# A change to a kernel

A Trainium2 kernel in Tile. Each change is traced through the code before it is run; then its result is given, and at the end why.

## The inputs

From the reference program:

~~~python
D_MODEL = 1024
BATCH = 1
SEQ = 512
DEPTH = 2
PLE_DIM = 256
Q_BLOCK = 128
RNN_WIDTH = 512
RNN_BLOCKS = 8
CONV_WIDTH = 4
LRU_C = 8.0
DSA_HEADS = 8
DSA_HEAD_DIM = 64
IDX_HEADS = 4
IDX_DIM = 64
DSA_TOPK_MAX = 256
MLA_HEADS = 16
MLA_Q_LORA = 512
MLA_KV_LORA = 256
MLA_NOPE = 64
MLA_ROPE = 32
MLA_V = 64
ROPE_BASE = 10000.0
D_FF = 4 * D_MODEL
DN_ALPHA = (2 * DEPTH) ** 0.25
DN_BETA = (8 * DEPTH) ** -0.25
LN_EPS = 1e-5
RMS_EPS = 1e-6
N_EVEN = (DEPTH + 1) // 2
N_ODD = DEPTH // 2
EVEN_SPLITS = (RNN_WIDTH, RNN_WIDTH, DSA_HEADS * DSA_HEAD_DIM, DSA_HEAD_DIM, DSA_HEAD_DIM,
               IDX_HEADS * IDX_DIM, IDX_DIM, IDX_HEADS)
EVEN_IN = sum(EVEN_SPLITS)
EVEN_MIX = RNN_WIDTH + DSA_HEADS * DSA_HEAD_DIM
MLA_DOWN = MLA_Q_LORA + MLA_KV_LORA + MLA_ROPE
MLA_MIX = MLA_HEADS * MLA_V
CTX_LEN = 256
GRID_W = 64
BLOCK = 128
WINDOW = 128
EPS = 1e-6
N_MOD = 6
D_FF_2 = 4 * D_MODEL
A_HEADS = 4
A_HEAD_DIM = D_MODEL // 8
A_WIDTH = A_HEADS * A_HEAD_DIM
B_HEADS = 8
def setup_inputs(seed=0):
    out = dict(first_inputs(seed))
    for name, value in second_inputs(seed + 1).items():
        if name != "x":
            out[name + "_2"] = value
    return out
def setup_inputs(seed=0):
    import zlib
    import numpy as np
    out = dict(_drawn_inputs(seed))
    spreads = {}
    factors = {'hy_conv_b': 6.707,
     'hy_ga_b': 8.0,
     'hy_gx_b': 8.0,
     'mla_q_norm': 8.0,
     'mla_kv_norm': 8.0,
     'norm1_g_2': 3.348,
     'mlstm_norm_g_2': 8.0,
     'swa_q_norm_g_2': 8.0,
     'swa_k_norm_g_2': 8.0,
     'swa_sink_2': 8.0,
     'c_q_norm_g_2': 8.0,
     'c_k_norm_g_2': 8.0}
    for name, (base, spread) in spreads.items():
        noise = np.random.default_rng([zlib.crc32(name.encode()), seed]).standard_normal(out[name].shape)
        drawn = base * np.exp(spread * noise) if base else spread * noise
        out[name] = __import__('jax').numpy.asarray(drawn.astype(out[name].dtype))
    for name, factor in factors.items():
        out[name] = (out[name] * factor).astype(out[name].dtype)
    return out
~~~

## The kernel

This version passes the check below. Parts that the changes do not touch are left out, as marked.

~~~python
import math
from contextlib import ExitStack, contextmanager
import concourse.bass as bass
import concourse.tile as tile
from concourse import mybir
from concourse._compat import with_exitstack
F32 = mybir.dt.float32
F32R = mybir.dt.float32r
BF = mybir.dt.bfloat16
AF = mybir.ActivationFunctionType
ALU = mybir.AluOpType
PSUM = bass.MemoryType.PSUM
P = 128
D = 1024
S = 512
NT = 4
# ... lines 17 to 21 left out
class Net:
    def __init__(self, ctx, tc, a):
        self.tc, self.nc, self.a = tc, tc.nc, a
# ... lines 25 to 36 stand in the diff
    def const(self, shape, dt=F32, name="c"):
        return self.cp.tile(shape, dt, name=self.nm(name))
    def raw(self, shape):
        return self.rawp.tile(shape, F32, tag="raw", name=self.nm("raw"))
    def wt(self, shape):
        return self.wtp.tile(shape, F32R, tag="wt", name=self.nm("wt"))
    def xrow(self):
        return self.xp.tile([P, D], F32, tag="x", name=self.nm("x"))
    def act(self, shape, dt=F32R):
        return self.actp.tile(list(shape), dt, tag="act", name=self.nm("act"))
    def sm(self, shape, dt=F32, tag="s", bufs=8):
        return self.smp.tile(list(shape), dt, tag=tag, name=self.nm("sm"), bufs=bufs)
    def ps(self, tag, shape=(P, 512)):
        pool, bufs = self.pst[tag]
        return pool.tile(list(shape), F32, tag=tag, name=self.nm(tag), bufs=bufs)
    @contextmanager
    def psum(self, **bufs):
        old = dict(self.pst)
        with self.tc.tile_pool(name=self.nm("ps"), bufs=1, space=PSUM) as p:
# ... lines 56 to 64 stand in the diff
    def split(self, hi, lo, src, scale=None):
        nc = self.nc
        if scale is None:
            nc.scalar.copy(hi, src)
            nc.vector.tensor_tensor(lo, src, hi.bitcast(F32), op=ALU.subtract)
# ... lines 70 to 85 stand in the diff
            self.nc.tensor.matmul(ps, lhsT=l, rhs=r, start=(i == 0), stop=(i == len(seq) - 1))
    def kview(self, w):
        return w.rearrange("(k p) n -> p k n", p=P)
    def bcast(self, t, vec):
        self.nc.sync.dma_start(t, bass.AP(tensor=vec.tensor, offset=vec.offset, ap=[[0, P], [1, vec.shape[0]]]))
        return t
    def new_xT(self, T=S, nk=8):
        return [[self.act([P, 4, T]) for _ in range(nk // 4)] for _ in range(2)]
    def xk(self, xT, k):
        return xT[0][k // 4][:, k % 4, :], xT[1][k // 4][:, k % 4, :]
    def to_T(self, row, xT, t, nk=8, c0=0):
        nc = self.nc
        for g in range(nk // 4):
            ps = self.ps("tp", [P, 4, P])
# ... lines 100 to 107 left out
    def layer_norm(self, row, g, b):
        nc = self.nc
        st = self.sm([P, 2, 6], tag="st", bufs=4)
# ... lines 111 to 114 left out
        rs = self.sm([P, 1])
        self.rsqrt(rs, mv[:, 1:2], 1.0, 1e-5)
# ... lines 117 to 143 stand in the diff
        nh = DFF // 512
        def up(c):
            hid = [self.act([P, 4, T]) for _ in range(2)]
            def ev(base):
                def f(i, ps):
                    r = tmp("r", [P, T], 2)
                    nc.scalar.activation(r, ps, AF.Relu)
                    nc.scalar.activation(hid[0][:, base + i, :], r, AF.Square)
                    q = tmp("q", [P, T], 2)
                    nc.vector.tensor_tensor(q, r, r, op=ALU.mult)
                    nc.vector.tensor_tensor(hid[1][:, base + i, :], q, hid[0][:, base + i, :].bitcast(F32), op=ALU.subtract)
                return f
            for s in range(2):
                c0 = c * 512 + s * 256
                self.lin_fm([w1v[:, :, c0:c0 + 256]], xT, T, ev(2 * s))
# ... lines 159 to 169 stand in the diff
            hid = up(c)
            if prev is not None:
                down(c - 1, prev)
            prev = hid
# ... lines 174 to 182 stand in the diff
    def setup(self):
        nc, a = self.nc, self.a
        self.ident = self.const([P, P], name="ident")
        nc.sync.dma_start(self.ident, a["c_ident"])
# ... lines 187 to 191 left out
        nc.vector.tensor_copy(self.identb, self.ident)
        nc.vector.tensor_copy(self.trib, self.tri)
# ... lines 194 to 199 stand in the diff
            rows.append(r)
        for i in range(2):
            xT = self.new_xT()
            for t in range(NT):
                self.to_T(rows[t], xT, t)
            if i == 0:
                mixT = self.hybrid(xT)
                w_out = a["hy_w_out"][0]
            else:
                mixT = self.mla(xT)
                w_out = a["mla_w_out"][0]
            with self.scope("post") as tmp:
                self.post(i, rows, mixT, w_out, tmp)
        return rows
# ... lines 214 to 220 stand in the diff
            nc.vector.scalar_tensor_tensor(z, z, ALPHA, ps, op0=ALU.mult, op1=ALU.add)
            if h == 1:
# ... lines 223 to 233 stand in the diff
        g2, b2 = (self.bcast(tmp(n[-1], [P, D]), a[n][i]) for n in ("ln2_g", "ln2_b"))
        def acc(h, t, ps, c):
            z = rows[t][:, h * 512:(h + 1) * 512]
            nc.vector.tensor_tensor(z, z, ps, op=ALU.add)
# ... lines 238 to 262 stand in the diff
        w = lambda c0, c1: wv[:, :, c0:c1]
        mixT = [[None, None], [None, None]]
        with self.scope("hy") as base:
            kk = base("kk")
            v = base("v", [P, NT, 64])
            iw = base("iw", [P, NT, 4])
            with self.scope("idx") as tmp:
# ... lines 270 to 272 left out
                def ev(i, ps):
                    nc.scalar.copy(ikk[0:64, :], ps[0:64])
                    nc.vector.tensor_copy(ikk[64:128, :], ps[0:64])
                    nc.scalar.copy(iwT, ps[64:68])
                self.lin_fm([w(1920, 1988)], xT, S, ev, tiles=[(0, 68)])
                pw = self.ps("tp", [P, NT, 4])
# ... lines 279 to 285 left out
                def ev(i, ps):
                    nc.scalar.copy(kk[0:64, :], ps[0:64])
                    nc.vector.tensor_copy(kk[64:128, :], ps[0:64])
                    nc.scalar.copy(vT, ps[64:128])
                self.lin_fm([w(1536, 1664)], xT, S, ev)
                pv = self.ps("tp", [P, NT, 64])
# ... lines 292 to 309 left out
    def select(self, t, iq, ikk, iw, base, tmp):
        nc = self.nc
        W = (t + 1) * P
        sc = tmp("sc", bufs=2)[:, :W]
        for h in range(4):
# ... lines 315 to 318 left out
            if h == 0:
                nc.vector.tensor_scalar(sc, ps[:, :W], 0.0, iw[:, t, 0:1], op0=ALU.max, op1=ALU.mult)
            else:
                r = tmp("r")
# ... lines 323 to 328 stand in the diff
            nc.vector.match_replace(sc, m8, sc, SENT)
        d = self.dm(t, base)
        nc.vector.tensor_scalar(sc, sc, 0.5 * SENT, BIG, op0=ALU.is_gt, op1=ALU.mult)
        nc.vector.tensor_tensor(d[:, :W], d[:, :W], sc, op=ALU.add)
# ... lines 333 to 339 left out
    def dsa(self, t, q, kk, v, d, mixT, tmp):
        nc = self.nc
        W = (t + 1) * P
        pt = [tmp(f"pt{e}", [P, NT, 4, P]) for e in range(2)]
        for h in range(8):
# ... lines 345 to 349 left out
            nc.scalar.activation(dh[:, :W], d[:, :W], AF.Copy, scale=2.0 ** -(h + 1))
            mn = self.sm([P, 1])
            nl = tmp("nl", bufs=3)
            nc.vector.tensor_tensor_reduce(out=nl[:, :W], in0=ps[:, :W], in1=dh[:, :W], scale=1.0, scalar=3e38,
                                           op0=ALU.add, op1=ALU.min, accum_out=mn)
            self.softmax_neg(nl[:, :W], nl[:, :W], mn)
            pp = self.ps("tp", [P, NT, P])
# ... lines 357 to 362 stand in the diff
                nc.tensor.matmul(po[par * 64:par * 64 + 64], lhsT=v[:, kb, :], rhs=pt[par][:, kb],
                                 start=(kb == 0), stop=(kb == t))
        sl = slice(t * P, (t + 1) * P)
        self.split(mixT[0][1][:, :, sl], mixT[1][1][:, :, sl], po)
    def rg_lru(self, w, xT, mixT, tmp):
        nc, a = self.nc, self.a
        pr = tmp("pr", [32, P])
# ... lines 370 to 372 left out
        pp = self.ps("tp", [P, 32])
# ... lines 374 to 390 left out
        for c in range(2):
            def ev(i, ps):
                f = 2 * c + i
                xr, y = un[:, f, :], xc[:, f, :]
                nc.scalar.copy(xr, ps)
                nc.vector.tensor_scalar(y, xr, pm[:, 12 + f:13 + f], pm[:, 16 + f:17 + f], op0=ALU.mult, op1=ALU.add)
                for j in range(3):
                    d = 3 - j
                    nc.vector.scalar_tensor_tensor(y[:, d:], xr[:, :S - d], pm[:, 4 * j + f:4 * j + f + 1], y[:, d:],
                                                   op0=ALU.mult, op1=ALU.add)
            self.lin_fm([w(c * 256, c * 256 + 256)], xT, S, ev)
        for f in range(4):
            pa, px = self.ps("mm"), self.ps("mm")
            nc.tensor.matmul(pa, lhsT=bd[0][:, f, :], rhs=xc[:, f, :], start=True, stop=True)
            nc.tensor.matmul(px, lhsT=bd[1][:, f, :], rhs=xc[:, f, :], start=True, stop=True)
            r, t, q = tmp("r"), tmp("t"), tmp("q")
            nc.scalar.activation(r, pa, AF.Tanh, scale=0.5, bias=hb[:, f:f + 1])
# ... lines 408 to 413 stand in the diff
            nc.vector.scalar_tensor_tensor(xc[:, f, :], r, 1.0, xc[:, f, :], op0=ALU.add, op1=ALU.mult)
        for f in range(4):
            nc.scalar.activation(un[:, f, :], un[:, f, :], AF.Sqrt, scale=-0.25)
# ... lines 417 to 419 left out
        for c in range(2):
            def ev(i, ps):
                f = 2 * c + i
                y, u = tmp("r"), tmp("q")
                nc.scalar.copy(y, ps)
                nc.scalar.activation(u, ps, AF.Square)
                nc.vector.tensor_scalar(u, u, 0.044715, 1.0, op0=ALU.mult, op1=ALU.add)
                nc.vector.tensor_tensor(u, u, y, op=ALU.mult)
                nc.scalar.activation(u, u, AF.Tanh, scale=GELU_C)
                nc.vector.scalar_tensor_tensor(u, u, 1.0, y, op0=ALU.add, op1=ALU.mult)
                nc.vector.scalar_tensor_tensor(av[:, f, :], u, 0.5, xc[:, f, :], op0=ALU.mult, op1=ALU.mult)
# ... lines 431 to 440 left out
        nc.scalar.activation(e, e, AF.Exp, scale=-1.0)
# ... lines 442 to 452 left out
    def mla(self, xT):
        nc, a = self.nc, self.a
        with self.scope("mla") as base:
            cqT = self.new_xT(nk=4)
            ck = self.act([P, 2, 2, S])
            ckT = (ck[:, 0], ck[:, 1])
            krT = base("krT", [32, S])
            with self.scope("down") as tmp:
                self.mla_down(xT, cqT, ckT, krT, tmp)
            ukv, uq = self.kview(a["mla_w_ukv"]), self.kview(a["mla_w_uq"])
            mixT = self.new_xT()
            with self.scope("att") as tmp:
                rc, sw = tmp("rc", [P, 2, S]), tmp("sw", [P, P])
# ... lines 466 to 472 stand in the diff
        return mixT
    def mla_down(self, xT, cqT, ckT, krT, tmp):
        nc, a = self.nc, self.a
        gn = tmp("gn", [P, 768])
        self.bcast(gn[:, 0:512], a["mla_q_norm"][0])
        self.bcast(gn[:, 512:768], a["mla_kv_norm"][0])
        cs = tmp("cs", [P, NT, 32])
        nc.gpsimd.dma_start(cs, a["c_mcs"].rearrange("t p c -> p t c"))
        def ev(h, t, ps):
            ms, rs = self.sm([P, 1]), self.sm([P, 1])
            n = 512 if h == 0 else 256
            y = tmp("y", bufs=3)
            nc.scalar.activation(y[:, :n], ps[:, :n], AF.Square, accum_out=ms)
            self.rsqrt(rs, ms, 1.0 / n, 1e-6)
            nc.vector.scalar_tensor_tensor(y[:, :n], ps[:, :n], rs[:, 0:1], gn[:, 512 * h:512 * h + n],
                                           op0=ALU.mult, op1=ALU.mult)
            if h == 0:
                self.to_T(y, cqT, t, nk=4)
                return
            kx, tm = self.sm([P, 32], tag="kx"), self.sm([P, 32], tag="kx")
            nc.vector.tensor_copy(kx, ps[:, 256:288])
            o1, o2 = y[:, 256:272], y[:, 272:288]
            co, si = cs[:, t, 0:16], cs[:, t, 16:32]
            nc.vector.tensor_tensor(o1, kx[:, 0:16], co, op=ALU.mult)
            nc.vector.tensor_tensor(tm[:, 0:16], kx[:, 16:32], si, op=ALU.mult)
            nc.vector.tensor_tensor(o1, o1, tm[:, 0:16], op=ALU.subtract)
            nc.vector.tensor_tensor(o2, kx[:, 16:32], co, op=ALU.mult)
            nc.vector.tensor_tensor(tm[:, 16:32], kx[:, 0:16], si, op=ALU.mult)
            nc.vector.tensor_tensor(o2, o2, tm[:, 16:32], op=ALU.add)
            pt = self.ps("tp", [P, 3, P])
            sl = slice(t * P, (t + 1) * P)
            for j in range(2):
                nc.tensor.transpose(pt[:, j, :], y[:, j * P:(j + 1) * P], self.ident)
            nc.tensor.transpose(pt[0:32, 2, :], y[:, 256:288], self.ident)
            self.split(ckT[0][:, :, sl], ckT[1][:, :, sl], pt[:, 0:2, :])
            nc.scalar.copy(krT[:, sl], pt[0:32, 2, :])
        self.lin_tm(a["mla_w_down"][0], xT, NT, ev, cols=((0, 512), (512, 800)))
# ... lines 510 to 522 stand in the diff
            if i < 2:
                for e in range(2):
                    nc.scalar.activation(q[i][0:64, e, :], ps[e * 64:e * 64 + 64], AF.Copy, scale=sc)
                return
            qr, q2 = base("qr"), base("q2")
            nc.scalar.activation(qr, ps, AF.Copy, scale=sc)
            p2 = self.ps("mm")
            nc.tensor.matmul(p2, lhsT=sw, rhs=qr, start=True, stop=True)
            nc.vector.tensor_tensor(q2, p2, rc[:, 1, :], op=ALU.mult)
            nc.vector.tensor_tensor(qr, qr, rc[:, 0, :], op=ALU.mult)
            for j in range(4):
                nc.vector.tensor_tensor(q[j // 2][64:96, j % 2, :], qr[32 * j:32 * j + 32], q2[32 * j:32 * j + 32],
                                        op=ALU.add)
        self.lin_fm([uq[:, :, g * 384:(g + 1) * 384]], cqT, S, ev)
# ... lines 537 to 548 stand in the diff
            for e in range(2):
                ps = self.ps("s")
                nc.tensor.matmul(ps[:, :W], lhsT=q[0:96, e, t * P:W], rhs=kk[0:96, e, :W], start=True, stop=False)
                nc.tensor.matmul(ps[:, t * P:W], lhsT=self.identb, rhs=self.trib, start=False, stop=True)
                mn, nl = self.sm([P, 1]), tmp("nl", bufs=3)
                nc.vector.tensor_reduce(mn, ps[:, :W], axis=mybir.AxisListType.X, op=ALU.min)
                self.softmax_neg(nl[:, :W], ps[:, :W], mn)
                pp = self.ps("tp", [P, NT, P])
                for kb in range(t + 1):
                    nc.tensor.transpose(pp[:, kb, :], nl[:, kb * P:(kb + 1) * P], self.ident)
                pt = tmp("pt", [P, NT, P], 3)
                nc.scalar.copy(pt[:, :t + 1, :], pp[:, :t + 1, :])
                pts.append(pt)
            for kb in range(t + 1):
                for e in range(2):
# ... lines 564 to 616 stand in the diff
        return t
    def modulate(self, rows, mod, v, i, xT, tmp):
        nc = self.nc
        sh, g = self.mod_row(tmp("sh", [P, D]), mod, v, i), self.mod_row(tmp("g", [P, D]), mod, v, i + 1)
        for t, r in enumerate(rows):
            h = tmp("h", [P, D], 2)
# ... lines 623 to 628 left out
    def gated_out(self, rows, w, mixT, mod, v, tmp):
        nc = self.nc
        gt = self.mod_row(tmp("gate", [P, D]), mod, v, 2)
        def ev(h, t, ps):
            sl = slice(h * 512, (h + 1) * 512)
            y = tmp("y", bufs=2)
            nc.vector.tensor_tensor(y, ps, gt[:, sl], op=ALU.mult)
            nc.vector.tensor_tensor(rows[t][:, sl], rows[t][:, sl], y, op=ALU.add)
        self.lin_tm(w, mixT, len(rows), ev)
    def gated_mlp(self, l, rows, mod, v):
        nc, a = self.nc, self.a
        n = len(rows)
        hT = self.new_xT(T=n * P)
        with self.scope("mod") as tmp:
            self.modulate(rows, mod, v, 3, hT, tmp)
        with self.scope("mlp") as tmp:
            gt = self.mod_row(tmp("gate", [P, D]), mod, v, 5)
            ys = [tmp("ys", [P, D], n) for _ in range(n)]
            def acc(h, t, ps, c):
                sl = slice(h * 512, (h + 1) * 512)
                y = ys[t][:, sl]
                if c == 0:
                    nc.scalar.copy(y, ps)
                else:
                    nc.vector.tensor_tensor(y, y, ps, op=ALU.add)
                if c == DFF // 512 - 1:
                    nc.vector.tensor_tensor(y, y, gt[:, sl], op=ALU.mult)
                    nc.vector.tensor_tensor(rows[t][:, sl], rows[t][:, sl], y, op=ALU.add)
# ... lines 657 to 665 stand in the diff
                    for t in range(2):
                        r = cx("c", [P, D], 2)
                        nc.sync.dma_start(r, a["ctx_2"][0, t * P:(t + 1) * P, :])
                        crow.append(r)
                    st = self.ab_layer(crow, mods[0], 1, None, keep)
                    self.gated_mlp(0, crow, mods[0], 1)
                    kv = self.c_keys_ctx(crow, mods[1], keep)
# ... lines 673 to 676 left out
    def ab_layer(self, rows, mod, v, st, keep):
        nc, a = self.nc, self.a
        n = len(rows)
        T = n * P
        ctx = st is None
        hT = self.new_xT(T=T)
        with self.scope("mod") as tmp:
            self.modulate(rows, mod, v, 0, hT, tmp)
        wv = self.kview(a["ab_w_in_2"][0])
        halves = lambda c0, c1: [[wv[:, g:g + 4, x:y] for x, y in zip(c0, c1)] for g in (0, 4)]
# ... lines 687 to 690 left out
        k0 = 0 if ctx else 2
        qbT, og = self.act([P, 4, T], F32), self.act([P, n, 512], F32)
        if True:
            with self.scope("ml") as ml:
# ... lines 695 to 697 left out
                with self.scope("qkv") as tmp:
# ... lines 699 to 702 left out
                    self.bcast(gbias, a["ab_gate_b_2"][0])
                    rope = None
# ... lines 705 to 711 stand in the diff
                                       rope and rope[:, t], tmp)
                        pt = self.ps("tp", [P, P])
                        nc.tensor.transpose(pt, y, self.ident)
# ... lines 715 to 721 stand in the diff
                        for j in range(4):
                            nc.tensor.transpose(pt[:, j, :], y[:, j].rearrange("p k d -> p (k d)"), self.ident)
# ... lines 724 to 735 stand in the diff
                qaT, kaT = self.act([P, 4, T], F32), self.act([P, 4, T], F32)
                for c in range(2):
                    self.lin_fm([wv[:, :, c * 256:c * 256 + 256]], hT, T,
                                lambda i, ps: nc.scalar.copy(qaT[:, 2 * c + i, :], ps))
                for c in range(2):
                    def ev_ka(i, ps):
                        f = 2 * c + i
                        nc.scalar.activation(kaT[:, f, :], ps, AF.Copy, scale=128 ** -0.5)
                        pt = self.ps("tp", [P, n, P])
                        for t in range(n):
                            nc.tensor.transpose(pt[:, t, :], kaT[:, f, t * P:(t + 1) * P], self.ident)
                        nc.scalar.copy(ktok[:, :, f * P:(f + 1) * P], pt)
                    self.lin_fm([wv[:, :, 512 + c * 256:768 + c * 256]], hT, T, ev_ka)
                mixT = self.new_xT(T=T)
                with self.scope("rec") as tmp, self.psum(qk=1, mb=1, ab=2):
                    self.mlstm(qaT, kaT, ktok, va, og, tk, n, st, ctx, mixT, tmp)
            with self.scope("swa") as tmp, self.psum(s2=2):
                self.swa(qbT, st, n, ctx, mixT, tmp)
# ... lines 754 to 771 stand in the diff
        sq, ms, rs = tmp("sq", bufs=2)[:, :n], self.sm([P, nh], tag="ms"), self.sm([P, nh], tag="ms")
        v = lambda x: x.rearrange("p (h d) -> p h d", d=d)
# ... lines 774 to 776 left out
        y = tmp("ny", bufs=2)[:, :n]
        nc.vector.tensor_tensor(v(y), v(ps), rs[:, :, None].to_broadcast([P, nh, d]), op=ALU.mult)
        gb = g[:, None, :].to_broadcast([P, nh, d])
        split = lambda x: x if len(out.shape) == 3 else x.rearrange("p (k j) d -> p k j d", k=2)
# ... lines 781 to 791 left out
        nc.vector.tensor_tensor(out, split(v(y)), split(v(z)), op=ALU.add)
    def gates(self, gt, n, st, ml):
        nc, a = self.nc, self.a
        T = n * P
        keep = {"g": ml("g_f", [P, n, 5, 36]), "b": ml("g_b", [P, n, 5, 4]), "cw": ml("cw", [P, 8, n])}
        with self.scope("gates") as tmp:
# ... lines 798 to 813 left out
                ps = self.ps("mm", [36, T])
# ... lines 815 to 825 left out
            for c in range(n):
                sl = slice(c * P, (c + 1) * P)
# ... lines 828 to 831 left out
            for c in range(n):
                sl = slice(c * P, (c + 1) * P)
# ... lines 834 to 839 left out
            for c in range(n):
                sl = slice(c * P, (c + 1) * P)
# ... lines 842 to 850 left out
            pc = self.ps("tp", [P, 8, n])
# ... lines 852 to 854 left out
                pt = self.ps("tp", [P, 5, 36])
# ... lines 856 to 858 left out
            pb = self.ps("tp", [P, n, 5, 4])
# ... lines 860 to 867 left out
    def mlstm(self, qaT, kaT, ktok, va, og, tk, n, st, ctx, mixT, tmp):
        nc, a = self.nc, self.a
        T = n * P
# ... lines 871 to 873 left out
        G, M, W, EM, IW = range(5)
        for h in range(4):
            qk = self.ps("qk", [P, T])
            for c in range(n):
                sl = slice(c * P, (c + 1) * P)
# ... lines 879 to 882 left out
            for d in range(2):
# ... lines 884 to 895 left out
                for s in range(n):
                    c = s if d == 0 else n - 1 - s
                    sl = slice(c * P, (c + 1) * P)
# ... lines 899 to 941 left out
            pt = self.ps("tp", [P, n, P])
# ... lines 943 to 945 left out
    def swa(self, qbT, st, n, ctx, mixT, tmp):
# ... lines 947 to 953 left out
        for t in range(n):
            if ctx:
                pieces, m0 = [(0, 256)], 0
            elif t == 0:
                pieces, m0 = [(256, 512), (0, 256)], 384
            else:
# ... lines 960 to 966 stand in the diff
                for j in range(4):
# ... lines 968 to 970 left out
                    for k0, k1 in pieces:
                        while k0 < k1:
                            w = min(k1 - k0, 512 - x % 512)
                            nc.tensor.matmul(ps[:, x:x + w], lhsT=qbT[o, j, t * P:(t + 1) * P], rhs=K[o, k0:k0 + w],
                                             start=True, stop=True)
                            x, k0 = x + w, k0 + w
# ... lines 977 to 986 left out
                for i, k in enumerate(keys):
                    pp = self.ps("tp", [P, 4, P])
# ... lines 989 to 991 left out
                    nc.scalar.copy(pt, pp)
                    nc.tensor.matmul(po[o], lhsT=V[:, k // P, o], rhs=pt, start=(i == 0), stop=(i == len(keys) - 1))
            sl = slice(t * P, (t + 1) * P)
            self.split(mixT[0][1][:, :, sl], mixT[1][1][:, :, sl], po)
    def c_keys(self, rows, hT, tmp, kT, vv, rope):
        nc, a = self.nc, self.a
# ... lines 998 to 1004 stand in the diff
            for j in range(2):
                nc.tensor.transpose(pt[:, j, :], y[:, j * P:(j + 1) * P], self.ident)
            sl = slice(t * P, (t + 1) * P)
            self.split(kT[0][:, :, sl], kT[1][:, :, sl], pt)
            self.split(vv[0][:, t, :], vv[1][:, t, :], ps[:, 256:512])
        self.lin_tmp([[wv[:, g:g + 4, 1024:1536]] for g in (0, 4)], hT, len(rows), ev)
    def c_keys_ctx(self, rows, mod, keep):
        kT = [keep(f"ck{i}", [P, 2, 256], dt=F32R) for i in range(2)]
        vv = [keep(f"cv{i}", [P, 2, 256], dt=F32R) for i in range(2)]
        hT = self.new_xT(T=256)
# ... lines 1015 to 1019 left out
    def c_layer(self, rows, mod, kv):
        nc, a = self.nc, self.a
        hT = self.new_xT()
        with self.scope("mod") as tmp:
            self.modulate(rows, mod, 0, 0, hT, tmp)
        with self.scope("c") as base:
            kl = ([base(f"lk{i}", [P, 2, S], dt=F32R) for i in range(2)],
                  [base(f"lv{i}", [P, NT, 256], dt=F32R) for i in range(2)])
            with self.scope("cq") as tmp:
                rope = tmp("rope", [P, NT, 2, P])
                nc.gpsimd.dma_start(rope, a["c_rope128"])
                self.c_keys(rows, hT, tmp, *kl, rope)
                gq = tmp("gq", [P, P])
                self.bcast(gq, a["c_q_norm_g_2"][0])
                nc.vector.tensor_scalar(gq, gq, -(128 ** -0.5), None, op0=ALU.mult)
# ... lines 1035 to 1041 stand in the diff
                        for j in range(4):
                            nc.tensor.transpose(pt[:, j, :], y[:, j * P:(j + 1) * P], self.ident)
                        sl = slice(t * P, (t + 1) * P)
                        self.split(qT[0][h][:, :, sl], qT[1][h][:, :, sl], pt)
                    self.lin_tmp([[wv[:, g:g + 4, h * 512:(h + 1) * 512]] for g in (0, 4)], hT, NT, ev)
            mixT = self.new_xT()
            with self.scope("cat") as tmp, self.psum(s2=2):
# ... lines 1049 to 1053 left out
    def c_attend(self, t, k, qT, kc, kl, mixT, tmp):
        nc = self.nc
        sl = slice(t * P, (t + 1) * P)
        ps_ = []
        for j in range(4):
            ps = self.ps("s2", [P, 1024])
            qh, ql = qT[0][k][:, j, sl], qT[1][k][:, j, sl]
            for x, kT in ((0, kl[0]), (512, kc[0])):
                self.mm3(ps[:, x:x + kT[0].shape[2]], [(qh, ql, kT[0][:, k, :], kT[1][:, k, :])])
            p, mn = tmp("p", [P, 768], 5), self.sm([P, 1])
# ... lines 1064 to 1070 stand in the diff
                nc.tensor.transpose(pp[:, j, :], ps_[j][:, i * P:(i + 1) * P], self.ident)
            ph, pl = tmp("ph", bufs=2, dt=F32R), tmp("pl", bufs=2, dt=F32R)
            self.split(ph, pl, pp.rearrange("p j q -> p (j q)"))
            vh, vl = (x[:, i % NT, k * P:(k + 1) * P] for x in (kl[1] if i < NT else kc[1]))
            for m, (l, r) in enumerate(((vh, ph), (vh, pl), (vl, ph))):
                nc.tensor.matmul(po, lhsT=l, rhs=r, start=(i == 0 and m == 0), stop=(i == 5 and m == 2))
        self.split(mixT[0][k][:, :, sl], mixT[1][k][:, :, sl], po.rearrange("p (j q) -> p j q", j=4))
# ... lines 1078 to 1139 left out
~~~

## The check

Each version is built for the chip and then run in the instruction-level simulator with its race detector on. The run must end, and the outputs must be finite and agree with the reference within bounds. A version can fail by a data race, a semaphore race, a deadlock, NaN or inf, wrong values, a read of memory that it has not written, or a refusal by the build. The simulator fills memory that was never written with NaN and refuses most reads of bytes that still belong to an earlier tile. Tile gives a tile its slot at its first write; tiles of one tag take their slots in the order in which the code first writes them, while other ready work may be reordered; a deadlock over slots is found when the kernel is built.

## Change 1, to the kernel above

~~~diff
--- before.py
+++ after.py
@@ -25,12 +25,14 @@
         pool = lambda **k: ctx.enter_context(tc.tile_pool(**k))
         self.cp = pool(name="const", bufs=1)
         self.rawp = pool(name="raw", bufs=2)
-        self.wtp = pool(name="wt", bufs=6)
+        self.wtp = pool(name="wt", bufs=11)
         self.xp = pool(name="x", bufs=4)
         self.actp = pool(name="act", bufs=8)
         self.smp = pool(name="sm", bufs=4)
         self.n = 0
         self.pst = {}
+        self.bg = []
+        self.dram = ctx.enter_context(tc.tile_pool(name="dram", bufs=1, space=bass.MemoryType.DRAM))
     def nm(self, s):
         self.n += 1
         return f"{s}_{self.n}"
@@ -56,9 +58,17 @@
             self.pst.update({k: (p, b) for k, b in bufs.items()})
             yield
         self.pst = old
+    def tick(self, n=1):
+        while n > 0 and self.bg:
+            n -= 1
+            if next(self.bg[0], None) is None:
+                self.bg.pop(0)
+    def drain(self):
+        while self.bg:
+            self.tick()
     @contextmanager
-    def scope(self, name):
-        with self.tc.tile_pool(name=self.nm(name), bufs=1) as p:
+    def scope(self, name, side="left"):
+        with self.tc.tile_pool(name=self.nm(name), bufs=1, side=side) as p:
             def tile_(tag, shape=(P, 512), bufs=1, dt=F32):
                 return p.tile(list(shape), dt, tag=tag, name=self.nm(tag), bufs=bufs)
             yield tile_
@@ -70,16 +80,33 @@
         else:
             nc.scalar.activation(hi, src, AF.Copy, scale=scale)
             nc.vector.scalar_tensor_tensor(lo, src, scale, hi.bitcast(F32), op0=ALU.mult, op1=ALU.subtract)
-    def weight(self, pieces):
+    def weight(self, pieces, cuts=()):
         k = pieces[0].shape[1]
         n = sum(p.shape[2] for p in pieces)
-        r, hi, lo = self.raw([P, k, n]), self.wt([P, k, n]), self.wt([P, k, n])
+        r = self.raw([P, k, n])
         c = 0
         for p in pieces:
             self.nc.sync.dma_start(r[:, :, c:c + p.shape[2]], p)
             c += p.shape[2]
-        self.split(hi, lo, r)
-        return hi, lo
+        parts = []
+        if cuts or k * n <= 1024:
+            e = [0, *cuts, n]
+            for c0, c1 in zip(e, e[1:]):
+                parts.append((0, k, c0, c1))
+        else:
+            parts = [(0, k // 2, 0, n), (k // 2, k, 0, n)]
+        held = []
+        for k0, k1, c0, c1 in parts:
+            hi, lo = self.wt([P, k1 - k0, c1 - c0]), self.wt([P, k1 - k0, c1 - c0])
+            self.split(hi, lo, r[:, k0:k1, c0:c1])
+            held.append((k0, k1, c0, c1, hi, lo))
+        def at(kk, x0, x1):
+            for k0, k1, c0, c1, hi, lo in held:
+                if k0 <= kk < k1 and c0 <= x0 and x1 <= c1:
+                    return hi[:, kk - k0, x0 - c0:x1 - c0], lo[:, kk - k0, x0 - c0:x1 - c0]
+            raise IndexError((kk, x0, x1))
+        at.shape = (k, n)
+        return at
     def mm3(self, ps, terms):
         seq = [(a, b) for a, _, b, _ in terms] + [(a, b) for a, _, _, b in terms] + [(a, b) for _, a, b, _ in terms]
         for i, (l, r) in enumerate(seq):
@@ -117,27 +144,29 @@
         nc.vector.scalar_tensor_tensor(row, row, mv[:, 0:1], g, op0=ALU.subtract, op1=ALU.mult)
         nc.vector.scalar_tensor_tensor(row, row, rs[:, 0:1], b, op0=ALU.mult, op1=ALU.add)
     def lin_fm(self, pieces, xT, T, evac, tiles=None):
-        hi, lo = self.weight(pieces)
-        nk = hi.shape[1]
-        n = hi.shape[2]
+        nk, n = pieces[0].shape[1], sum(p.shape[2] for p in pieces)
         tiles = tiles or [(c, P) for c in range(0, n, P)]
-        for i, (c, w) in enumerate(tiles):
+        w = self.weight(pieces, [c for c, _ in tiles[1:] if c % (1024 // nk) == 0])
+        for i, (c, m) in enumerate(tiles):
             ps = self.ps("mm", [P, T])
-            self.mm3(ps[:w], [(hi[:, k, c:c + w], lo[:, k, c:c + w], *self.xk(xT, k)) for k in range(nk)])
+            self.mm3(ps[:m], [(*w(k, c, c + m), *self.xk(xT, k)) for k in range(nk)])
             evac(i, ps)
+    def lin_tmp(self, groups, xT, nt, evac):
+        ws = [self.weight(p) for p in groups]
+        n = ws[0].shape[1]
+        for t in range(nt):
+            ps = self.ps("mm", [P, n])
+            sl = slice(t * P, (t + 1) * P)
+            terms = []
+            for k in range(4 * len(ws)):
+                xh, xl = self.xk(xT, k)
+                terms.append((xh[:, sl], xl[:, sl], *ws[k // 4](k % 4, 0, n)))
+            self.mm3(ps, terms)
+            evac(t, ps)
     def lin_tm(self, w, xT, nt, evac, nk=8, cols=((0, 512), (512, 1024))):
         wv = self.kview(w)
         for h, (c0, c1) in enumerate(cols):
-            ws = [self.weight([wv[:, g:g + 4, c0:c1]]) for g in range(0, nk, 4)]
-            for t in range(nt):
-                ps = self.ps("mm", [P, c1 - c0])
-                terms = []
-                for k in range(nk):
-                    xh, xl = self.xk(xT, k)
-                    terms.append((xh[:, t * P:(t + 1) * P], xl[:, t * P:(t + 1) * P],
-                                  ws[k // 4][0][:, k % 4, :], ws[k // 4][1][:, k % 4, :]))
-                self.mm3(ps, terms)
-                evac(h, t, ps)
+            self.lin_tmp([[wv[:, g:g + 4, c0:c1]] for g in range(0, nk, 4)], xT, nt, lambda t, ps: evac(h, t, ps))
     def mlp(self, w1, w2, xT, T, acc, tmp):
         nc = self.nc
         w1v, w2v = self.kview(w1), self.kview(w2)
@@ -159,11 +188,11 @@
             return hid
         def down(c, hid):
             for h in range(2):
-                hi, lo = self.weight([w2v[:, c * 4:c * 4 + 4, h * 512:(h + 1) * 512]])
+                w = self.weight([w2v[:, c * 4:c * 4 + 4, h * 512:(h + 1) * 512]])
                 for t in range(T // P):
                     ps = self.ps("mm")
                     self.mm3(ps, [(hid[0][:, k, t * P:(t + 1) * P], hid[1][:, k, t * P:(t + 1) * P],
-                                   hi[:, k, :], lo[:, k, :]) for k in range(4)])
+                                   *w(k, 0, 512)) for k in range(4)])
                     acc(h, t, ps, c)
         prev = None
         for c in range(nh):
@@ -174,9 +203,10 @@
         down(nh - 1, prev)
     def run(self, out):
         self.setup()
-        with self.psum(mm=3, s=2, tp=2, po=1):
+        with self.psum(mm=2, s=2, tp=2, po=1, ad=1):
             rows = self.first_block()
-        with self.psum(mm=2, tp=1, po=1):
+            self.drain()
+        with self.psum(mm=2, tp=2):
             self.second_block(rows)
         for t, r in enumerate(rows):
             self.nc.sync.dma_start(out[0, t * P:(t + 1) * P, :], r)
@@ -194,6 +224,7 @@
     def first_block(self):
         nc, a = self.nc, self.a
         rows = []
+        self.bg.append(self.ada_all())
         for t in range(NT):
             r = self.xrow()
             nc.sync.dma_start(r, a["x"][0, t * P:(t + 1) * P, :])
@@ -214,7 +245,7 @@
     def post(self, i, rows, mixT, w_out, tmp):
         nc, a = self.nc, self.a
         g1, b1 = (self.bcast(tmp(n[-1], [P, D]), a[n][i]) for n in ("ln1_g", "ln1_b"))
-        pp = self.ple_proj(i, tmp)
+        pTs = [self.ple_in(i, t, tmp) for t in range(NT)]
         hT = self.new_xT()
         def ev(h, t, ps):
             z = rows[t][:, h * 512:(h + 1) * 512]
@@ -223,11 +254,16 @@
                 self.layer_norm(rows[t], g1, b1)
                 self.to_T(rows[t], hT, t)
         self.lin_tm(w_out, mixT, NT, ev)
+        wp, wpv = [None, None], self.kview(a["ple_w_proj"][i])
         def evg(h, t, ps):
+            if wp[h] is None:
+                wp[h] = self.weight([wpv[:, :, h * 512:(h + 1) * 512]])
             sl = slice(h * 512, (h + 1) * 512)
             th = tmp("th", bufs=2)
             nc.scalar.activation(th, ps, AF.Tanh, scale=0.5)
-            nc.vector.scalar_tensor_tensor(th, th, 1.0, pp[t][:, sl], op0=ALU.add, op1=ALU.mult)
+            pp = self.ps("mm")
+            self.mm3(pp, [(pTs[t][0][:, k, :], pTs[t][1][:, k, :], *wp[h](k, 0, 512)) for k in range(2)])
+            nc.vector.scalar_tensor_tensor(th, th, 1.0, pp, op0=ALU.add, op1=ALU.mult)
             z = rows[t][:, sl]
             nc.vector.scalar_tensor_tensor(z, z, ALPHA, th, op0=ALU.mult, op1=ALU.add)
         self.lin_tm(a["ple_w_gate"][i], hT, NT, evg)
@@ -238,25 +274,16 @@
             if c == DFF // 512 - 1 and h == 1:
                 self.layer_norm(rows[t], g2, b2)
         self.mlp(a["mlp_w1"][i], a["mlp_w2"][i], hT, S, acc, tmp)
-    def ple_proj(self, i, tmp):
-        nc, a = self.nc, self.a
-        pT = [tmp("pT", [P, 2, S], 2, F32R) for _ in range(2)]
-        for t in range(NT):
-            pr = tmp("pr", [P, 256], 2)
-            nc.sync.dma_start(pr, a["p"][i, 0, t * P:(t + 1) * P, :])
-            ps = self.ps("tp", [P, 2, P])
-            for j in range(2):
-                nc.tensor.transpose(ps[:, j, :], pr[:, j * P:(j + 1) * P], self.ident)
-            self.split(pT[0][:, :, t * P:(t + 1) * P], pT[1][:, :, t * P:(t + 1) * P], ps, scale=0.5)
-        hi, lo = self.weight([self.kview(a["ple_w_proj"][i])])
-        out = [tmp("pp", [P, D], 4) for _ in range(NT)]
-        for t in range(NT):
-            for h in range(2):
-                ps = self.ps("mm")
-                self.mm3(ps, [(pT[0][:, k, t * P:(t + 1) * P], pT[1][:, k, t * P:(t + 1) * P],
-                               hi[:, k, h * 512:(h + 1) * 512], lo[:, k, h * 512:(h + 1) * 512]) for k in range(2)])
-                nc.scalar.copy(out[t][:, h * 512:(h + 1) * 512], ps)
-        return out
+    def ple_in(self, i, t, tmp):
+        nc, a = self.nc, self.a
+        pr = tmp("pr", [P, 256])
+        nc.sync.dma_start(pr, a["p"][i, 0, t * P:(t + 1) * P, :])
+        ps = self.ps("tp", [P, 2, P])
+        for j in range(2):
+            nc.tensor.transpose(ps[:, j, :], pr[:, j * P:(j + 1) * P], self.ident)
+        pT = [tmp("pT", [P, 2, P], 8, F32R) for _ in range(2)]
+        self.split(pT[0], pT[1], ps, scale=0.5)
+        return pT
     def hybrid(self, xT):
         nc, a = self.nc, self.a
         wv = self.kview(a["hy_w_in"][0])
@@ -323,6 +350,7 @@
                 nc.scalar.activation(r[:, :W], ps[:, :W], AF.Relu)
                 nc.vector.scalar_tensor_tensor(sc, r[:, :W], iw[:, t, h:h + 1], sc, op0=ALU.mult, op1=ALU.add)
         nc.vector.tensor_tensor(sc[:, t * P:], sc[:, t * P:], self.tri, op=ALU.subtract)
+        self.tick(3)
         for _ in range(16):
             m8 = self.sm([P, 8], tag="m8")
             nc.vector.max(m8, sc)
@@ -357,6 +385,7 @@
             for kb in range(t + 1):
                 nc.tensor.transpose(pp[:, kb, :], nl[:, kb * P:(kb + 1) * P], self.ident)
             nc.scalar.copy(pt[h % 2][:, :t + 1, h // 2, :], pp[:, :t + 1, :])
+        self.tick(3)
         po = self.ps("po", [P, 4, P])
         for kb in range(t + 1):
             for par in range(2):
@@ -408,6 +437,7 @@
             nc.scalar.activation(av[:, f, :], r, AF.Exp, scale=c8h[:, f:f + 1], bias=c8h[:, f:f + 1])
             nc.scalar.activation(t, r, AF.Tanh, scale=c8h[:, f:f + 1], bias=c8h[:, f:f + 1])
             nc.scalar.activation(q, av[:, f, :], AF.Square)
+            self.tick(3)
             nc.vector.scalar_tensor_tensor(un[:, f, :], q, 1.0, t, op0=ALU.add, op1=ALU.mult)
             r = tmp("r")
             nc.scalar.activation(r, px, AF.Tanh, scale=0.5, bias=hb[:, 4 + f:5 + f])
@@ -466,7 +496,7 @@
                 nc.gpsimd.dma_start(rc, a["c_mrope"])
                 nc.gpsimd.dma_start(sw, a["c_swap"])
                 for g in range(4):
-                    q, kk = ([tmp(n, [P, 2, S], 3) for _ in range(2)] for n in "qk")
+                    q, kk = ([tmp(n, [P, 2, S], 2) for _ in range(2)] for n in "qk")
                     vr = self.mla_group(g, q, kk, ukv, uq, cqT, ckT, krT, rc, sw, tmp)
                     for i in range(2):
                         self.mla_pair(2 * g + i, q[i], kk[i], [vr[:, t, i * P:(i + 1) * P] for t in range(NT)], mixT, tmp)
@@ -510,13 +540,12 @@
     def mla_group(self, g, q, kk, ukv, uq, cqT, ckT, krT, rc, sw, base):
         nc = self.nc
         sc = -(96 ** -0.5)
-        wh, wl = self.weight([ukv[:, :, g * 512:(g + 1) * 512]])
+        w = self.weight([ukv[:, :, g * 512:(g + 1) * 512]])
         vr = base("v", [P, NT, 256], 2)
         for i in range(2):
             nc.gpsimd.dma_start(kk[i][64:96], krT[:, None, :].to_broadcast([32, 2, S]))
             ps = self.ps("mm")
-            cl = slice(i * P, (i + 1) * P)
-            self.mm3(ps, [(wh[:, k, cl], wl[:, k, cl], ckT[0][:, k, :], ckT[1][:, k, :]) for k in range(2)])
+            self.mm3(ps, [(*w(k, i * P, i * P + P), ckT[0][:, k, :], ckT[1][:, k, :]) for k in range(2)])
             for e in range(2):
                 nc.scalar.copy(kk[i][0:64, e, :], ps[e * 64:e * 64 + 64])
         def ev(i, ps):
@@ -537,12 +566,13 @@
         for t in range(NT):
             ps = self.ps("mm", [P, 256])
             sl = slice(t * P, (t + 1) * P)
-            self.mm3(ps, [(ckT[0][:, k, sl], ckT[1][:, k, sl], wh[:, k, 256:512], wl[:, k, 256:512]) for k in range(2)])
+            self.mm3(ps, [(ckT[0][:, k, sl], ckT[1][:, k, sl], *w(k, 256, 512)) for k in range(2)])
             nc.scalar.copy(vr[:, t, :], ps)
         return vr
     def mla_pair(self, j, q, kk, v, mixT, tmp):
         nc = self.nc
         po = self.ps("po")
+        self.tick(3)
         for t in range(NT):
             W = (t + 1) * P
             pts = []
@@ -564,53 +594,57 @@
                     nc.tensor.matmul(po[e * 64:e * 64 + 64, t * P:W], lhsT=v[kb][:, e * 64:e * 64 + 64],
                                      rhs=pts[e][:, kb, :], start=(kb == 0), stop=(kb == t))
         self.split(mixT[0][j // 4][:, j % 4, :], mixT[1][j // 4][:, j % 4, :], po)
-    def ada(self, tmp, dram):
+    def ada_start(self, tmp):
         nc, a = self.nc, self.a
         cr = tmp("cr", [16, P])
         nc.gpsimd.dma_start(cr[0:8], a["c_2"][0].rearrange("(k p) -> k p", p=P))
         nc.gpsimd.dma_start(cr[8:16], a["c_ctx_2"].rearrange("(k p) -> k p", p=P))
         pc = self.ps("tp", [P, 16])
         nc.tensor.transpose(pc, cr, self.ident[0:16, 0:16])
-        cx, th, sc = tmp("cx", [P, 16]), tmp("th", [P, 16]), tmp("sc", [P, 8, 2])
+        cx, th, sc = tmp("cx", [P, 16]), tmp("th", [P, 16]), tmp("sc", [P, 8, 32])
+        nc.gpsimd.memset(sc, 0.0)
         nc.scalar.copy(cx, pc)
         nc.scalar.activation(th, cx, AF.Tanh, scale=0.5)
         nc.vector.tensor_scalar(th, th, 1.0, 0.5, op0=ALU.add, op1=ALU.mult)
         for v in range(2):
             nc.vector.tensor_tensor(sc[:, :, v], th[:, 8 * v:8 * v + 8], cx[:, 8 * v:8 * v + 8], op=ALU.mult)
-        out = []
-        for l in range(2):
-            wv = self.kview(a["ada_w_2"][l])
-            md, bi, gn = (tmp(n, [P, 12, P]) for n in ("md", "bi", "gn"))
-            md_dram = dram.tile([2, 12, 4, P], F32, name=self.nm("mod"))
-            for x in (md, bi, gn):
-                nc.gpsimd.memset(x, 0.0)
-            bv = a["ada_b_2"][l].rearrange("(c j n) -> j c n", j=4, n=P)
+        return sc
+    def ada_all(self):
+        md = [self.dram.tile([2, 12, 4, P], F32, name=self.nm("mod")) for _ in range(2)]
+        self.mods = [m.rearrange("v c j n -> v (c j n)") for m in md]
+        with self.scope("ada", "right") as tmp:
+            sc = self.ada_start(tmp)
+            yield True
+            for l in range(2):
+                yield from self.ada(l, sc, md[l], tmp)
+    def ada(self, l, sc, md_dram, tmp):
+        nc, a = self.nc, self.a
+        wv = self.kview(a["ada_w_2"][l])
+        def rows(tag, v, c):
+            t = tmp(tag, [P, P])
+            nc.gpsimd.dma_start(t, bass.AP(tensor=v.tensor, offset=v.offset + c * 512, ap=[[P, 4], [0, 32], [1, P]]))
+            return t
+        gain = {2: ("norm1_g_2", 0), 3: ("norm1_g_2", 1), 8: ("norm2_g_2", 0), 9: ("norm2_g_2", 1)}
+        for c in range(12):
+            bi = rows("bi", a["ada_b_2"][l], c)
+            ps = self.ps("ad", [P, P])
+            for k0 in range(0, 8, 2):
+                r = tmp("raw", [P, 2, 512], 3)
+                nc.sync.dma_start(r, wv[:, k0:k0 + 2, c * 512:(c + 1) * 512])
+                for k in range(2):
+                    for j in range(4):
+                        nc.tensor.matmul(ps[32 * j:32 * j + 32], lhsT=sc[:, k0 + k, :], rhs=r[:, k, j * P:(j + 1) * P],
+                                         start=(k0 + k == 0), stop=(k0 + k == 7))
+                if k0 == 2:
+                    yield True
+            md = tmp("md", [P, P], 2)
+            nc.vector.tensor_tensor(md, ps, bi, op=ALU.add)
+            if c in gain:
+                n, x = gain[c]
+                nc.vector.scalar_tensor_tensor(md, md, 1.0, rows("gn", a[n][l], x), op0=ALU.add, op1=ALU.mult)
             for j in range(4):
-                for v in range(2):
-                    nc.gpsimd.dma_start(bi[32 * j + v:32 * j + v + 1], bv[j:j + 1])
-                    for c, n in ((2, "norm1_g_2"), (8, "norm2_g_2")):
-                        nc.gpsimd.dma_start(gn[32 * j + v:32 * j + v + 1, c:c + 2],
-                                            a[n][l].rearrange("(c j n) -> j c n", j=4, n=P)[j:j + 1])
-            for c in range(12):
-                ps = self.ps("mm", [P, P])
-                for kh in range(2):
-                    r = self.raw([P, 4, 512])
-                    nc.sync.dma_start(r, wv[:, 4 * kh:4 * kh + 4, c * 512:(c + 1) * 512])
-                    for k in range(4):
-                        for j in range(4):
-                            nc.tensor.matmul(ps[32 * j:32 * j + 2], lhsT=sc[:, 4 * kh + k, :],
-                                             rhs=r[:, k, j * P:(j + 1) * P], start=(kh + k == 0),
-                                             stop=(kh == 1 and k == 3))
-                for j in range(4):
-                    sl = slice(32 * j, 32 * j + 2)
-                    nc.vector.tensor_tensor(md[sl, c, :], ps[sl], bi[sl, c, :], op=ALU.add)
-            for c in (2, 8):
-                nc.vector.scalar_tensor_tensor(md[:, c:c + 2], md[:, c:c + 2], 1.0, gn[:, c:c + 2],
-                                               op0=ALU.add, op1=ALU.mult)
-            for j in range(4):
-                nc.gpsimd.dma_start(md_dram[:, :, j, :], md[32 * j:32 * j + 2])
-            out.append(md_dram.rearrange("v c j n -> v (c j n)"))
-        return out
+                nc.gpsimd.dma_start(md_dram[:, c, j, :], md[32 * j:32 * j + 2])
+            yield True
     def mod_row(self, t, mod, v, i):
         src = mod[v, i * D:(i + 1) * D]
         self.nc.gpsimd.dma_start(t, bass.AP(tensor=src.tensor, offset=src.offset, ap=[[0, P], [1, D]]))
@@ -657,9 +691,8 @@
             self.mlp(a["mlp_w1_2"][l], a["mlp_w2_2"][l], hT, n * P, acc, tmp)
     def second_block(self, rows):
         nc, a = self.nc, self.a
-        with self.tc.tile_pool(name="dram", bufs=1, space=bass.MemoryType.DRAM) as dram:
-            with self.scope("ada") as tmp:
-                mods = self.ada(tmp, dram)
+        mods = self.mods
+        if True:
             with self.scope("ckv") as keep:
                 with self.scope("cx") as cx:
                     crow = []
@@ -705,7 +738,7 @@
                     if not ctx:
                         rope = tmp("rope", [P, NT, 2, 64])
                         nc.gpsimd.dma_start(rope, a["c_rope64"])
-                    def ev_gk(h, t, ps):
+                    def ev_gk(t, ps):
                         nc.vector.tensor_tensor(gt[:, t, :], ps[:, 0:16], gbias, op=ALU.add)
                         y = tmp("ky", [P, P], 2)
                         self.head_norm(y.rearrange("p (h d) -> p h d", d=64), ps[:, 16:144], 2, 64, ngk,
@@ -715,7 +748,7 @@
                         nc.scalar.copy(st["k"][:, (k0 + t) * P:(k0 + t + 1) * P], pt)
                         nc.scalar.copy(st["v"][:, k0 + t, :], ps[:, 144:272])
                     self.lin_tmp(halves((2048, 2576), (2064, 2832)), hT, n, ev_gk)
-                    def ev_qb(h, t, ps):
+                    def ev_qb(t, ps):
                         y = tmp("qy", [P, 4, 2, 64], 2)
                         self.head_norm(y.rearrange("p j k d -> p k j d"), ps, 8, 64, ngq, rope and rope[:, t], tmp)
                         pt = self.ps("tp", [P, 4, P])
@@ -724,12 +757,12 @@
                         nc.scalar.copy(qbT[:, :, t * P:(t + 1) * P], pt)
                     self.lin_tmp(halves((2064,), (2576,)), hT, n, ev_qb)
                 tk = self.gates(gt, n, st, ml)
-                self.lin_tmp(halves((1024,), (1536,)), hT, n, lambda h, t, ps: nc.scalar.copy(
+                self.lin_tmp(halves((1024,), (1536,)), hT, n, lambda t, ps: nc.scalar.copy(
                     va[:, t, :, 0:128], ps.rearrange("p (h d) -> p h d", d=P)))
                 gh = ml("gh")
                 self.bcast(gh, a["mlstm_norm_g_2"][0])
                 nc.vector.tensor_scalar(gh, gh, 0.5, None, op0=ALU.mult)
-                def ev_og(h, t, ps):
+                def ev_og(t, ps):
                     nc.scalar.activation(og[:, t, :], ps, AF.Tanh, scale=0.5)
                     nc.vector.scalar_tensor_tensor(og[:, t, :], og[:, t, :], 1.0, gh, op0=ALU.add, op1=ALU.mult)
                 self.lin_tmp(halves((1536,), (2048,)), hT, n, ev_og)
@@ -754,18 +787,6 @@
         with self.scope("out") as tmp:
             self.gated_out(rows, a["ab_w_out_2"], mixT, mod, v, tmp)
         return st
-    def lin_tmp(self, halves, xT, nt, evac):
-        ws = [self.weight(p) for p in halves]
-        w = ws[0][0].shape[2]
-        for t in range(nt):
-            ps = self.ps("mm", [P, w])
-            terms = []
-            for k in range(4 * len(ws)):
-                xh, xl = self.xk(xT, k)
-                terms.append((xh[:, t * P:(t + 1) * P], xl[:, t * P:(t + 1) * P],
-                              ws[k // 4][0][:, k % 4, :], ws[k // 4][1][:, k % 4, :]))
-            self.mm3(ps, terms)
-            evac(0, t, ps)
     def head_norm(self, out, ps, nh, d, g, rope, tmp, eps=1e-6):
         nc = self.nc
         n = nh * d
@@ -960,7 +981,7 @@
                 pieces, m0 = [(0, 256), (256 + (t - 1) * P, min(768, 256 + (t + 2) * P))], 0
             keys = [k for p in pieces for k in range(p[0], p[1], P)]
             W = len(keys) * P
-            po = self.ps("po", [P, 4, P])
+            po = self.ps("mm", [P, 4, P])
             for kv in range(2):
                 o = slice(kv * 64, kv * 64 + 64)
                 ps_ = []
@@ -998,7 +1019,7 @@
         wv = self.kview(a["c_w_in_2"][0])
         gk = tmp("gk", [P, P])
         self.bcast(gk, a["c_k_norm_g_2"][0])
-        def ev(h, t, ps):
+        def ev(t, ps):
             y = tmp("ky", [P, 256], 2)
             self.head_norm(y.rearrange("p (h d) -> p h d", d=P), ps[:, 0:256], 2, P, gk, rope and rope[:, t], tmp)
             pt = self.ps("tp", [P, 2, P])
@@ -1035,7 +1056,7 @@
                 wv = self.kview(a["c_w_in_2"][0])
                 qT = self.new_xT()
                 for h in range(2):
-                    def ev(_, t, ps):
+                    def ev(t, ps):
                         y = tmp("qy", bufs=2)
                         self.head_norm(y.rearrange("p (h d) -> p h d", d=P), ps, 4, P, gq, rope[:, t], tmp)
                         pt = self.ps("tp", [P, 4, P])
@@ -1064,7 +1085,7 @@
             nc.vector.tensor_reduce(mn, ps[:, :768], axis=mybir.AxisListType.X, op=ALU.min)
             self.softmax_neg(p, ps[:, :768], mn)
             ps_.append(p)
-        po = self.ps("po")
+        po = self.ps("mm")
         for i in range(6):
             pp = self.ps("tp", [P, 4, P])
             for j in range(4):
~~~

### Trace

1. Hunks in diff order.
- `__init__`: pool `wt` goes from 6 to 11 slots; `self.bg` and a DRAM pool are added.
- `tick`/`drain`: these step a generator list. `scope` gains `side`.
- `weight`: returns a lookup `at` over parts, each with its own hi/lo `wt` tiles.
- `lin_fm`, `lin_tmp`, `lin_tm`, `down`: use `at`; `lin_tmp` moves up and its `evac` takes `(t, ps)`.
- `run`: PSUM is `mm=2, s=2, tp=2, po=1, ad=1`, then `mm=2, tp=2`.
- `post`: `ple_in` replaces `ple_proj`; the projection moves into `evg`.
- `select`, `dsa`, `rg_lru`, `mla_pair`: each gains `self.tick(3)`.
- `mla`: q and k go from 3 slots to 2. `mla_group`: uses `w(...)`.
- `ada`: becomes a generator with 32-column stationary operands, PSUM tag `ad`, and chunked `bi`, `gn`, `md`.
- Second block: reads `self.mods`; evac signatures change; `po` becomes tag `mm`.

2. `weight` shapes. `lin_fm` with nk=8, n=256: `1024 // nk` is 128, so cuts are [128], giving parts (0,8,0,128) and (0,8,128,256). Tile 0 asks `w(k, 0, 128)` and tile 1 asks `w(k, 128, 256)`; each falls inside one part. The 68-column call has no cut and k*n=544, so one part. The 384-column query projection with nk=4: step 256, cuts [256], parts 0-256 and 256-384; tiles at 0, 128, 256 all fit. `lin_tmp` with [4,512] gives two k halves. The 288-column piece gives 4*288=1152, again halves, and `w(k % 4, 0, n)` finds k=0,1 in the first and 2,3 in the second. `ukv` has 2*512=1024: one part, which serves columns 0-128, 128-256 and 256-512. No printed request reaches `raise IndexError`.

3. Can `wt` deadlock? `lin_tmp` with two groups holds 2*2*2=8 tiles. In `post`, `evg` at h=0, t=0 adds `wp[0]`, one part, two tiles: 10 of 11. First writes run A(8), wp0(2), B(8), wp1(2). B's first tile takes the eleventh slot; its second needs an A tile, whose last reader is the h=0, t=3 matmul. That matmul needs PSUM slots freed by evacuations using only A and wp0. So the chain ends. At h=1, B(8) and wp1(2) fit the same way. `mla_group` holds 2 for `ukv` plus 4 for `uq`, 6 in all. Raw has two slots, each released after its splits.

4. PSUM in the first block: 2+2+2+1+1=8 banks. With `mm` cut to two, `evg` is the new nesting: ps0, pp0, ps1. The `Tanh` reads ps0 before pp0 is needed, so ps1 gets that slot; pp1 waits for the `scalar_tensor_tensor` on pp0. `rg_lru` holds `pa` and `px`, exactly two, and the next `pa` waits only for the earlier Tanh. In `mla_group`, `ps` and `p2` make two; `ps` is freed by the copy into `qr`.

5. PSUM in the second block: 2+2 banks, plus `s2=2` of [P,1024], two banks each: 8. For the recurrence, `qk`, `mb`, `ab` total 4: 8. The two printed `po` allocations there become `mm`. Each holds one of two `mm` slots while its own loop uses `tp`, in `swa` also `s2`. Whether unprinted `mlstm` lines name `po` cannot be seen.

6. Generator life. The first tick opens the `ada` scope and sets `self.mods`. Yields: 1 + 2*12*2 = 49. Ticks, if `select` runs for three t and `dsa` for four: `rg_lru` 12, `select` 9, `dsa` 12, `mla_pair` 24, total 57. So it ends inside MLA, and `self.drain()` covers any remainder before the PSUM pool closes. The scope is the only one on `"right"`, so closing it out of order with the left scopes disturbs no nesting. `tick` occurs in `mla_pair` after `po` is named but before it is written; no slot is held by that.

7. Does an `ad` accumulation survive a yield? For chunk c, four j write `ps[32 * j:32 * j + 32]`, with start at k=0 and stop at k=7. The Trainium skill's PSUM page makes the zero region bank × written quadrants, so the four starts do not clear one another. Work between yields uses other tags, hence other banks. All four use K=128, so no different row tiles meet in the bank. The next chunk's start waits for the `md` add, since `ad` has one slot.

8. Unwritten reads. `lhsT=sc[:, k0 + k, :]` reads 32 columns; `nc.gpsimd.memset(sc, 0.0)` covers them and columns 0 and 1 are then written. So all 128 partitions of `ps` are written, and `ps + bi` reads whole tiles. `bi` and `gn` come from `ap=[[P, 4], [0, 32], [1, P]]`: partition 32j+r gets v[c*512 + 128j + n]. At c=0, j=0 it starts at 0; at c=11, j=3 it ends at 6143, the last of 6*1024. For gains, c=2,3,8,9 take x=0 or 1, offsets 0 and 512 of 1024.

9. That DMA pairs a (4,32,128) source with a [128,128] destination. Both have 16384 elements in the same order, and the DMA page allows a repeating source. Whether the builder insists on equal ranks is not settled by printed lines; the Trainium skill does not say.

10. DRAM. `md_dram[:, c, j, :]` is [2,128], matching `md[32 * j:32 * j + 2]`. Flat order (c j n) equals the weight's column order, so `mod_row` at i*1024 reads chunks 2i and 2i+1. i=1 and i=4 are the gained chunks. Both tiles have distinct names from `nm`, as did the two of the old loop, which also had one buffer and lived together. The first `mod_row` follows the drain in program order, so each read has its writes recorded earlier.

11. `ple_in`: four t, two `pT` each, 8 slots of 1 KiB; all live until `evg`. `pr` has one slot, reloaded after its transposes. The 0.5 scale stays in `pT`, so (tanh+1)*pp keeps its value. Only one PSUM input enters that operation.

12. Space in MLA, in bytes per partition. Act 65536, raw 16384, wt 11*4096=45056, x 16384: 143360. MLA scopes: krT 2048, rc 4096, sw 512, q, k, v 8192 each, qr and q2 4096, nl and pt 6144 each: 47616. Ada: raw 12288, sc 1024, md 1024, cr, bi, gn 512 each, small 128: 16000. Sum 206976 of about 212,800, leaving about 5,800 for `sm` and constants. Printed `sm` tags take about 2 KiB and printed constants about 1.5 KiB. It fits on what is printed, though omitted constants narrow it. Cutting q and k to two still holds the two tiles per group, because group g+1 writes after group g's pairs.

13. Weighing: no printed line gives a race, a slot cycle, an unwritten read or a wrong value. The riskiest new access is the rank-3 `bi`/`gn` DMA, closed on values by equal element order but not on builder rules; next come the about 5,800 bytes in MLA. The forecast is a pass, with a build refusal as the main alternative.

Verdict before the run: it passes the check (chance of passing: 80 in 100).

### Result

The version passed the check.

## Why change 1 passed

A near version deadlocked:

~~~text
DeadlockException: Deadlock detected!
Tile raw_629_2678 (needed by I-2679, InstDMACopy from kernel.py::89) is waiting for a slot of tag 'raw' of pool 'raw' (bufs=2); all of that tag's slots are held by raw_615_2554, raw_624_2668.
Tile wt_618_2560 (needed by I-2562, InstTensorCopy from kernel.py::78) is waiting for a slot of tag 'wt' of pool 'wt' (bufs=10); all of that tag's slots are held by wt_602_2532, wt_603_2533, wt_604_2536, wt_605_2537, wt_611_2546, wt_612_2547, wt_613_2550, wt_614_2551, wt_616_2556, wt_617_2557.
[cut]
~~~

From that version to this one:

~~~diff
--- before.py
+++ after.py
@@ -26,5 +26,5 @@
         self.cp = pool(name="const", bufs=1)
         self.rawp = pool(name="raw", bufs=2)
-        self.wtp = pool(name="wt", bufs=10)
+        self.wtp = pool(name="wt", bufs=11)
         self.xp = pool(name="x", bufs=4)
         self.actp = pool(name="act", bufs=8)
@@ -247,5 +247,4 @@
         g1, b1 = (self.bcast(tmp(n[-1], [P, D]), a[n][i]) for n in ("ln1_g", "ln1_b"))
         pTs = [self.ple_in(i, t, tmp) for t in range(NT)]
-        wp = self.weight([self.kview(a["ple_w_proj"][i])])
         hT = self.new_xT()
         def ev(h, t, ps):
@@ -256,10 +255,13 @@
                 self.to_T(rows[t], hT, t)
         self.lin_tm(w_out, mixT, NT, ev)
+        wp, wpv = [None, None], self.kview(a["ple_w_proj"][i])
         def evg(h, t, ps):
+            if wp[h] is None:
+                wp[h] = self.weight([wpv[:, :, h * 512:(h + 1) * 512]])
             sl = slice(h * 512, (h + 1) * 512)
             th = tmp("th", bufs=2)
             nc.scalar.activation(th, ps, AF.Tanh, scale=0.5)
             pp = self.ps("mm")
-            self.mm3(pp, [(pTs[t][0][:, k, :], pTs[t][1][:, k, :], *wp(k, h * 512, h * 512 + 512)) for k in range(2)])
+            self.mm3(pp, [(pTs[t][0][:, k, :], pTs[t][1][:, k, :], *wp[h](k, 0, 512)) for k in range(2)])
             nc.vector.scalar_tensor_tensor(th, th, 1.0, pp, op0=ALU.add, op1=ALU.mult)
             z = rows[t][:, sl]
@@ -620,5 +622,5 @@
         wv = self.kview(a["ada_w_2"][l])
         def rows(tag, v, c):
-            t = tmp(tag, [P, P], 2)
+            t = tmp(tag, [P, P])
             nc.gpsimd.dma_start(t, bass.AP(tensor=v.tensor, offset=v.offset + c * 512, ap=[[P, 4], [0, 32], [1, P]]))
             return t
~~~

The weakest place is `post`, where the projection weights share the `wt` pool with `lin_tmp`. `lin_tmp` takes both groups before its first matmul: two groups, two k halves, hi and lo, so 8 tiles.

The near version called `self.weight([self.kview(a["ple_w_proj"][i])])` before `self.lin_tm(w_out, mixT, NT, ev)`. That weight is [P, 2, 1024], so 2*1024 exceeds 1024, it splits into two halves and takes 4 tiles, kept until `evg`. With 8 for `w_out` that is 12 wanted of 10.

The message fits: by the order of their numbers wt_602 to wt_605 are the projection tiles (the four tiles of `hT` and one raw tile take 606 to 610), wt_611 to wt_614 the first `w_out` group, wt_616 and wt_617 half of the second. wt_618 never gets a slot. Its raw_615 stays held, and raw_629 waits behind it.

Eleven slots alone would not hold 12 (not run). What keeps this version right is `if wp[h] is None:` with `wp[h] = self.weight([wpv[:, :, h * 512:(h + 1) * 512]])`. Each half is 2*512 = 1024, one part, 2 tiles, first written, in code order, after all of `w_out`'s tiles and after the gate group of the same half. The peak need is 8 + 2 = 10, within 11.

The deciding rule, from the code and the message: tiles live together must not exceed the tag's slots.

On a chip. No chip run of this version is shown, and a pass in the simulator leaves that open.

The trace in hindsight. The forecast was right. Step 3 decided it: A(8), wp0(2), B(8), wp1(2) against eleven slots, which recounts correctly. Recounted with the same result: step 6's 49 yields and 57 ticks, step 8's 6143, step 12's 206976 bytes and about 5,800 left. Step 5 left open whether unprinted `mlstm` lines name `po`, step 9 whether the builder accepts the three-dimensional source for `bi` and `gn`, and step 12 rested partly on omitted constants. The pass settles all three for the build and the simulator.

To carry over. When a change keeps a weight alive across a helper that draws from the same pool tag, add its tiles, after any splitting into parts, to the most the helper holds before its first matmul, and compare the sum with the slots.
